# A change to a kernel

A Trainium2 kernel in Tile for eight cores. Each change is traced through the code before it is run; then its result is given, and at the end why.

## The inputs

From the reference program:

~~~python
D_MODEL = 1024
BATCH = 1
SEQ = 1024
DEPTH = 1
EPS = 1e-6
A_HEAD_DIM = 64
A_HEADS_PER_GROUP = 4
A_GROUPS = ((128, 1), (512, 4), (2048, 16))
A_HEADS = A_HEADS_PER_GROUP * len(A_GROUPS)
A_WIDTH = A_HEADS * A_HEAD_DIM
A_OUT = A_HEADS_PER_GROUP * A_HEAD_DIM
A_ROT_DIM = A_HEAD_DIM // 4
A_ROPE_THETA = 500000.0
B_HEADS = 8
B_NOPE = 64
B_ROPE = 32
B_QK = B_NOPE + B_ROPE
B_V = 64
B_Q_RANK = 512
B_KV_RANK = 256
B_ROPE_THETA = 10000.0
B_BLOCK = 128
B_OUT = B_HEADS * B_V
D_FF = 4 * D_MODEL
IN_A = 3 * A_WIDTH
IN_B = B_Q_RANK + B_KV_RANK + B_ROPE
IN_G = 2 * D_MODEL
IN_TOTAL = IN_A + IN_B + IN_G
kernel_name = "hybrid_dilated_swa_mla_block"
_drawn_inputs = setup_float32
def setup_float32(seed: int = 0) -> dict:
    key = jax.random.key(0)
    ks = jax.random.split(key, 18)
    f = jnp.float32
    def w(k, shape):
        return jax.random.normal(k, shape, f) * (shape[0] ** -0.5)
    def gain(k, n):
        return 1.0 + 0.05 * jax.random.normal(k, (n,), f)
    return {
        "x": jax.random.normal(ks[0], (BATCH, SEQ, D_MODEL), f),
        "norm_mix_pre": gain(ks[1], D_MODEL),
        "w_in": w(ks[2], (D_MODEL, IN_TOTAL)),
        "b_gate": 0.02 * jax.random.normal(ks[3], (IN_G,), f),
        "mla_q_norm": gain(ks[4], B_Q_RANK),
        "mla_w_uq": w(ks[5], (B_Q_RANK, B_HEADS * B_QK)),
        "mla_kv_norm": gain(ks[6], B_KV_RANK),
        "mla_w_ukv": w(ks[7], (B_KV_RANK, B_HEADS * (B_NOPE + B_V))),
        "w_o_a": w(ks[8], (A_OUT, D_MODEL)),
        "w_o_b": w(ks[9], (B_OUT, D_MODEL)),
        "w_out": w(ks[10], (D_MODEL, D_MODEL)),
        "norm_mix_post": gain(ks[11], D_MODEL),
        "norm_mlp_pre": gain(ks[12], D_MODEL),
        "w_ff1": w(ks[13], (D_MODEL, D_FF)),
        "w_ff2": w(ks[14], (D_FF, D_MODEL)),
        "norm_mlp_post": gain(ks[15], D_MODEL),
    }
def setup_float32(seed=0):
    import zlib
    import numpy as np
    out = dict(_drawn_inputs(seed))
    spreads = {}
    factors = {'b_gate': 8.0}
    for name, (base, spread) in spreads.items():
        noise = np.random.default_rng([zlib.crc32(name.encode()), seed]).standard_normal(out[name].shape)
        drawn = base * np.exp(spread * noise) if base else spread * noise
        out[name] = __import__('jax').numpy.asarray(drawn.astype(out[name].dtype))
    for name, factor in factors.items():
        out[name] = (out[name] * factor).astype(out[name].dtype)
    return out
def setup_inputs():
    return {k: jnp.asarray(v).astype(jnp.bfloat16) for k, v in setup_float32(0).items()}
~~~

## The kernel

This version passes the check below.

~~~python
import ml_dtypes
import numpy as np
from contextlib import ExitStack
import concourse.bass as bass
import concourse.tile as tile
from concourse import mybir
from concourse.kernels.custom_comms.operand import DstId, remote_transfer
from concourse.libnrt import PhysicalAddress, get_dma_mask_from_physical, logical_to_physical_core_id
from concourse.masks import make_identity
F32 = mybir.dt.float32
BF16 = mybir.dt.bfloat16
ACT = mybir.ActivationFunctionType
ALU = mybir.AluOpType
AX = mybir.AxisListType
P = 128
NC = 8
EPS = 1e-6
ALL = ("core_a", "core_b", "hbm")
NEG = -1.0e30
GROUPS = [list(range(NC))]
WIN = (0, 24, 56, 80)
QS = [min(max(16 * b - 8, 0), 96) for b in range(8)]
def input_shard_spec() -> dict[str, tuple]:
    return {
        "mla_w_uq": (None, ALL),
        "mla_w_ukv": (None, ALL),
        "w_ff1": (None, "hbm"),
        "w_ff2": ("hbm", None),
    }
def _tables():
    tok = np.arange(1024, dtype=np.float64)
    fa = 500000.0 ** (-(np.arange(8) * 2.0 / 16))
    fb = 10000.0 ** (-(np.arange(16) * 2.0 / 32))
    aa = (tok[:, None].astype(np.float32) * fa.astype(np.float32)[None]).astype(np.float64)
    ab = (tok[:, None].astype(np.float32) * fb.astype(np.float32)[None]).astype(np.float64)
    cs = np.concatenate(
        [np.cos(aa), np.sin(aa), 0.125 * np.cos(aa), 0.125 * np.sin(aa), np.cos(ab), np.sin(ab)], axis=1
    )
    cs = cs.reshape(128, 8, 64).transpose(1, 0, 2).astype(np.float32)
    order = (np.arange(128)[None, :] * 8 + np.arange(8)[:, None]).reshape(-1)
    sc = 96.0 ** -0.5
    ct = np.cos(ab[order]).T * sc
    st = np.sin(ab[order]).T * sc
    qt = np.concatenate([ct, ct, st, st], axis=0)
    masks = np.zeros((8, 128, 1408), np.float32)
    i = np.arange(128)
    r = np.arange(8)
    for c in range(8):
        t = 8 * i + c
        m0 = np.full((128, 8, 48), NEG)
        for j in range(4):
            ks = 8 * (WIN[j] + np.arange(48))[None, :] + r[:, None]
            tq = t[32 * j : 32 * j + 32]
            m0[32 * j : 32 * j + 32] = np.where(np.abs(tq[:, None, None] - ks[None]) <= 64, 0.0, NEG)
        masks[c, :, 0:384] = m0.reshape(128, 384)
        sub = 2 * i + c // 4
        k1 = 2 * i[:, None] + np.array([c // 4, 1 - c // 4])[None, :]
        masks[c, :, 384:640] = np.where(np.abs(sub[:, None, None] - k1.T[None]) <= 64, 0.0, NEG).reshape(128, 256)
        same = np.where((i[:, None] % 2) == (i[None, :] % 2), 0.0, NEG)
        masks[c, :, 640:768] = same
        for b in range(8):
            k0 = 8 * (16 * b + i % 16) + i // 16
            masks[c, :, 768 + 32 * b : 800 + 32 * b] = np.where(np.abs(k0[:, None] - t[None, QS[b] : QS[b] + 32]) <= 64, 0.0, NEG)
        masks[c, :, 1024:1280] = np.where(np.abs(k1[:, :, None] - sub[None, None, :]) <= 64, 0.0, NEG).reshape(128, 256)
        masks[c, :, 1280:1408] = same
    return cs, qt.astype(ml_dtypes.bfloat16), masks.astype(ml_dtypes.bfloat16)
def kernel(tc: tile.TileContext, ins: dict, outs: list) -> None:
    nc = tc.nc
    cs_np, qt_np, mk_np = _tables()
    cs_d = nc.inline_tensor(cs_np, name="rope_rows")
    qt_d = nc.inline_tensor(qt_np, name="rope_cols")
    mk_d = nc.inline_tensor(mk_np, name="band_masks")
    with ExitStack() as es:
        const = es.enter_context(tc.sbuf_pool(name="const", bufs=1))
        wp = es.enter_context(tc.sbuf_pool(name="wp", bufs=7))
        mm = es.enter_context(tc.psum_pool(name="mm", bufs=4))
        big = es.enter_context(tc.psum_pool(name="big", bufs=2))
        at = const
        def mm_tile(shape, dt=F32):
            return mm.tile(shape, dt, name="mm", tag="mm")
        def big_tile():
            return big.tile([P, 1024], F32, name="big", tag="big")
        def bc(ap, shape):
            return ap.to_broadcast(shape)
        warm = const.tile([P, 1], F32, name="warm")
        nc.vector.memset(warm[:], 0.0)
        nc.scalar.activation(warm[:], warm[:], ACT.Exp)
        es.enter_context(tc.manual_schedule(engines={mybir.EngineType.PE, mybir.EngineType.SP}))
        g_pre = const.tile([P, 8], BF16, name="g_pre")
        nc.scalar.dma_start(out=g_pre[:], in_=ins["norm_mix_pre"][:].rearrange("(p k) -> p k", k=8))
        SYNC = mybir.DependencyInfo(mybir.DependencyClass.Sync, mybir.DependencyReason.DATA)
        NOSYNC = mybir.DependencyInfo(mybir.DependencyClass.NoSync, mybir.DependencyReason.DATA)
        queue = []
        def wload(out, in_, after=None):
            d = nc.sync.dma_start(out=out, in_=in_)
            if len(queue) >= 3:
                tc.add_manual_dep(d.ins, queue[-3].ins.name, SYNC, reason="keep few weight loads in flight")
            if after is not None:
                tc.add_manual_dep(d.ins, after.ins.name, SYNC, reason="let the exchange go first")
            queue.append(d)
        win = ins["w_in"][:].rearrange("(p k) n -> p k n", k=8)
        def load_w(cols, src=win, after=None):
            t = wp.tile([P, 8, 512], BF16, name="w", tag="w")
            o = 0
            for a, b in cols:
                kk = 4 if b - a == 512 else 8
                for k in range(0, 8, kk):
                    wload(t[:, k : k + kk, o : o + b - a], src[:, k : k + kk, a:b], after)
                o += b - a
            return t
        def load_rows(src, lo, nk):
            t = wp.tile([P, 4, 1024], BF16, name="w", tag="w")
            for k in range(0, nk, 2):
                wload(t[:, k : k + 2, :], src.rearrange("(k p) n -> p k n", p=P)[:, lo + k : lo + k + 2, :])
            return t
        w_qc = wp.tile([P, 8, 512], BF16, name="w", tag="w")
        wload(w_qc[:, 0:2, :], win[:, 0:2, 2304:2816])
        pid = nc.sync.partition_id()
        x_sb = const.tile([P, 1024], BF16, name="x_sb")
        nc.sync.dma_start(out=x_sb[:], in_=ins["x"][0].rearrange("(i c) d -> i c d", c=NC)[:, bass.ds(pid, 1), :].squeeze(1))
        wload(w_qc[:, 2:5, :], win[:, 2:5, 2304:2816])
        wload(w_qc[:, 5:8, :], win[:, 5:8, 2304:2816])
        cs = const.tile([P, 64], F32, name="cs")
        nc.sync.dma_start(out=cs[:], in_=cs_d[bass.ds(pid, 1), :, :].squeeze(0))
        w_kv = load_w([(2816, 3104)])
        w_k = load_w([(768, 1280)])
        uq = const.tile([P, 4, 128], BF16, name="uq")
        ukv = const.tile([P, 2, 128], BF16, name="ukv")
        gq = const.tile([P, 4], BF16, name="gq")
        gkv = const.tile([P, 2], BF16, name="gkv")
        qtab = const.tile([P, 1024], BF16, name="qtab")
        with nc.allow_non_contiguous_dma(reason="small gains"):
            nc.sync.dma_start(out=uq[:, :, 0:96], in_=ins["mla_w_uq"][:].rearrange("(k p) n -> p k n", p=P))
            nc.sync.dma_start(out=ukv[:], in_=ins["mla_w_ukv"][:].rearrange("(k p) n -> p k n", p=P))
            nc.sync.dma_start(out=gq[:], in_=ins["mla_q_norm"][:].rearrange("(k p) -> p k", p=P))
            nc.sync.dma_start(out=gkv[:], in_=ins["mla_kv_norm"][:].rearrange("(k p) -> p k", p=P))
        nc.sync.dma_start(out=qtab[64:128, :], in_=qt_d[:, :])
        ident = const.tile([P, P], BF16, name="ident")
        make_identity(nc, ident[:])
        send_c = at.tile([P, 2, P], BF16, name="send_c")
        send_pe = at.tile([P, P], BF16, name="send_pe")
        send_q = at.tile([P, 4, P], BF16, name="send_q")
        send_k = at.tile([64, 8, P], BF16, name="send_k")
        send_v = [at.tile([P, 256], BF16, name=f"send_v{g}") for g in range(2)]
        kT = at.tile([97, 1024], BF16, name="kT")
        nc.vector.memset(kT[96:97, :], 1.0)
        k2a = at.tile([64, 4, P], BF16, name="k2a")
        v2 = at.tile([P, 4, P], BF16, name="v2")
        nc.vector.memset(v2[:, :, 64:128], 1.0)
        v1a = at.tile([P, 2, 4, P], BF16, name="v1a")
        nc.vector.memset(v1a[:, :, :, 64:128], 1.0)
        ones = const.tile([P, P], BF16, name="ones")
        nc.vector.memset(ones[:], 1.0)
        vb = at.tile([P, 8, 65], BF16, name="vb")
        nc.vector.memset(vb[:, :, 64:65], 1.0)
        pairs = const.tile([P, P], F32, name="pairs")
        for a in range(2):
            nc.vector.tensor_copy(pairs[:, 64 * a : 64 * a + 64], ident[:, 0:64])
            pairs_op = nc.vector.tensor_tensor(pairs[:, 64 * a : 64 * a + 64], pairs[:, 64 * a : 64 * a + 64], ident[:, 64:128], ALU.add)
        mhalf = const.tile([P, 1], F32, name="mhalf")
        nc.vector.memset(mhalf[:], -0.5)
        mone = const.tile([P, 1], F32, name="mone")
        nc.vector.memset(mone[:], -1.0)
        junk = const.tile([P, 1024], BF16, name="junk")
        def mean_sq(src, n, name, acc=None, scale=None, after=None):
            s = acc if acc is not None else const.tile([P, 1], F32, name=name)[:]
            w = src.shape[-1]
            op = nc.scalar.activation(junk[:, 0:w], src, ACT.Square, scale=n**-0.5 if scale is None else scale, accum_out=s)
            if after is not None:
                tc.add_manual_dep(op.ins, after.ins.name, NOSYNC, reason="the chunks first")
            return s
        def rpow(ms, name, eps):
            r = const.tile([P, 1], F32, name=name)
            t = const.tile([P, 1], F32, name=name + "_t")
            nc.gpsimd.tensor_scalar(t[:], ms, eps, None, ALU.add)
            nc.gpsimd.tensor_tensor(r[:], t[:], mhalf[:], ALU.pow)
            return r
        zeros = const.tile([P, 512], BF16, name="zeros")
        nc.gpsimd.memset(zeros[:], 0.0)
        def spin(n):
            pw = mm_tile([P, 512])
            for _ in range(n):
                nc.tensor.matmul(pw[:], lhsT=zeros[:, 0:P], rhs=zeros[:], start=True, stop=True)
        xr = const.tile([P, 8, P], BF16, name="xr")
        xT = const.tile([P, 8, P], BF16, name="xT")
        xs = const.tile([P, 1024], BF16, name="xs")
        def x_T(dst, src, b):
            pT = mm_tile([P, 4, P], BF16)
            for k in range(4):
                nc.tensor.transpose(pT[:, k, :], src[:, 4 * b + k :: 8], ident[:])
            return nc.vector.tensor_tensor(dst[:, 4 * b : 4 * b + 4, :], pT[:], bc(g_pre[:, 4 * b : 4 * b + 4].unsqueeze(2), [P, 4, P]), ALU.mult)
        spin(5)
        x_T(xr, x_sb, 0)
        xr_done = x_T(xr, x_sb, 1)
        msx = const.tile([P, 1], F32, name="msx")
        nc.gpsimd.tensor_scalar(msx[:], mean_sq(x_sb[:], 1024.0, "ssq_x"), EPS, None, ALU.add)
        rx = const.tile([P, 1], F32, name="rx")
        nc.gpsimd.tensor_tensor(rx[:], msx[:], mhalf[:], ALU.pow)
        eps_x = const.tile([P, 1], F32, name="eps_x")
        nc.gpsimd.tensor_scalar(eps_x[:], msx[:], EPS, None, ALU.mult)
        nc.gpsimd.tensor_scalar(cs[:, 32:64], cs[:, 32:64], rx[:], None, ALU.mult)
        xs_op = nc.vector.tensor_scalar(xs[:], x_sb[:], rx[:], None, ALU.mult)
        tc.add_manual_dep(xs_op.ins, xr_done.ins.name, NOSYNC, reason="the latents' chunks first")
        fillers = []
        def fill(n):
            while n > 0 and fillers:
                try:
                    next(fillers[0])
                    n -= 1
                except StopIteration:
                    fillers.pop(0)
        def finish(g):
            while g in fillers:
                fill(1)
        def queue_fill(g):
            fillers.append(g)
            return g
        def proj_steps(w, n, done):
            ps = mm_tile([P, 512])
            for k in range(8):
                nc.tensor.matmul(ps[:, 0:n], lhsT=xT[:, k, :], rhs=w[:, k, 0:n], start=(k == 0), stop=(k == 7))
                if k == 7:
                    done(ps)
                yield
        def proj(w, n):
            got = []
            for _ in proj_steps(w, n, got.append):
                pass
            return got[0]
        rt1 = at.tile([P, 128], F32, name="rt1")
        rt2 = at.tile([P, 128], F32, name="rt2")
        def rope(dst, src, heads, half, c_off, s_off):
            x4 = src.rearrange("p h (two f) -> p h two f", two=2)
            cc = bc(cs[:, c_off : c_off + half].unsqueeze(1).unsqueeze(1), [P, heads, 2, half])
            ss = bc(cs[:, s_off : s_off + half].unsqueeze(1).unsqueeze(1), [P, heads, 2, half])
            n = heads * 2 * half
            t1 = rt1[:, 0:n].rearrange("p (h two f) -> p h two f", two=2, f=half)
            t2 = rt2[:, 0:n].rearrange("p (h two f) -> p h two f", two=2, f=half)
            nc.vector.tensor_tensor(t1, x4, cc, ALU.mult)
            nc.vector.tensor_tensor(t2, x4, ss, ALU.mult)
            nc.vector.tensor_tensor(dst[:, :, 0:half], t1[:, :, 0, :], t2[:, :, 1, :], ALU.subtract)
            nc.vector.tensor_tensor(dst[:, :, half : 2 * half], t1[:, :, 1, :], t2[:, :, 0, :], ALU.add)
        ps = mm_tile([P, 512])
        for k in range(8):
            nc.tensor.matmul(ps[:], lhsT=xr[:, k, :], rhs=w_qc[:, k, :], start=(k == 0), stop=(k == 7))
            if k == 1:
                spin(2)
            if k in (4, 7):
                x_T(xT, xs, k // 5)
        rq = rpow(mean_sq(ps[:], 512.0, "ssq_q"), "rq", eps_x[:])
        qc = at.tile([P, 512], BF16, name="qc")
        nc.vector.tensor_scalar(qc[:], ps[:], rq[:], None, ALU.mult)
        ps = mm_tile([P, 512])
        for k in range(8):
            nc.tensor.matmul(ps[:, 0:288], lhsT=xr[:, k, :], rhs=w_kv[:, k, 0:288], start=(k == 0), stop=(k == 7))
        rkv = rpow(mean_sq(ps[:, 0:256], 256.0, "ssq_kv"), "rkv", eps_x[:])
        kvc = at.tile([P, 288], BF16, name="kvc")
        rope(kvc[:, 256:288].unsqueeze(1), ps[:, 256:288].unsqueeze(1), 1, 16, 32, 48)
        kv_op = nc.vector.tensor_scalar(kvc[:, 0:256], ps[:, 0:256], rkv[:], None, ALU.mult)
        kps = []
        ksteps = proj_steps(w_k, 512, kps.append)
        pT = mm_tile([P, 8, P], BF16)
        for k in range(4):
            nc.tensor.transpose(pT[:, k, :], qc[:, 128 * k : 128 * k + 128], ident[:])
        q_op = nc.vector.tensor_copy(send_q[:], pT[:, 0:4, :])
        tc.add_manual_dep(kv_op.ins, q_op.ins.name, NOSYNC, reason="the queries' latents first")
        for _ in range(4):
            next(ksteps)
        pK = mm_tile([P, 8, P], BF16)
        for k in range(2):
            nc.tensor.transpose(pK[:, k, :], kvc[:, 128 * k : 128 * k + 128], ident[:])
        nc.tensor.transpose(pK[64:96, 2, :], kvc[:, 256:288], ident[:])
        nc.vector.tensor_copy(send_c[:], pK[:, 0:2, :])
        ready = nc.vector.tensor_copy(send_pe[64:96, :], pK[64:96, 2, :])
        w_v = load_w([(1536, 2048)], after=ready)
        w_q0 = load_w([(0, 512)])
        w_2 = load_w([(512, 768), (1280, 1536)])
        masks = const.tile([P, 1408], BF16, name="masks")
        nc.sync.dma_start(out=masks[:], in_=mk_d[bass.ds(pid, 1), :, :].squeeze(0))
        w_v2 = load_w([(2048, 2304)])
        brow = const.tile([16, P], BF16, name="brow")
        nc.sync.dma_start(out=brow[:], in_=ins["b_gate"][:].rearrange("(n p) -> n p", p=P))
        w_g = [load_w([(3104 + 512 * j, 3616 + 512 * j)]) for j in range(4)]
        w_oa = load_rows(ins["w_o_a"][:], 0, 2)
        w_ob = load_rows(ins["w_o_b"][:], 0, 4)
        g_mp = const.tile([P, 1024], BF16, name="g_mp")
        nc.sync.dma_start(out=g_mp[:], in_=ins["norm_mix_post"][:].partition_broadcast(P))
        g_fp = const.tile([P, 512], BF16, name="g_fp")
        for hf in range(2):
            nc.sync.dma_start(out=g_fp[64 * hf : 64 * hf + 64, :], in_=ins["norm_mlp_post"][512 * hf : 512 * hf + 512].partition_broadcast(64))
        g_fpre = const.tile([P, 8], BF16, name="g_fpre")
        with nc.allow_non_contiguous_dma(reason="small gains"):
            nc.sync.dma_start(out=g_fpre[:], in_=ins["norm_mlp_pre"][:].rearrange("(k p) -> p k", p=P))
        w_out = [load_rows(ins["w_out"][:], 4 * j, 4) for j in range(2)]
        wf1 = ins["w_ff1"][:].rearrange("(k p) n -> p k n", p=P)
        w_f1 = [load_w([(512 * j, 512 * j + 512)], src=wf1) for j in range(4)]
        w_f2 = [load_rows(ins["w_ff2"][:], 4 * j, 4) for j in range(4)]
        def qk_rows(ps, lo, n, scale, name, coff):
            h = n // 64
            t = at.tile([P, n], BF16, name=name)
            nc.scalar.activation(t[:], ps[:, lo : lo + n], ACT.Copy, scale=scale)
            rope(t[:].rearrange("p (h e) -> p h e", e=64)[:, :, 0:16], ps[:, lo : lo + n].rearrange("p (h e) -> p h e", e=64)[:, :, 0:16], h, 8, coff, coff + 8)
            return t
        def heads_T(dst, s):
            pT = mm_tile([P, 8, P], BF16)
            n = s.shape[-1] // P
            for k in range(n):
                nc.tensor.transpose(pT[:, k, :], s[:, P * k : P * k + P], ident[:])
            nc.vector.tensor_copy(dst[0:64, 0 : 2 * n : 2, :], pT[0:64, 0:n, :])
            nc.vector.tensor_copy(dst[0:64, 1 : 2 * n : 2, :], pT[64:128, 0:n, :])
        def gather(dst, src, sem):
            inc = cc.remote_dma_broadcast_einops(dst[:].rearrange("p r s t -> p r (s t)"), src[:].rearrange("p s t -> p (s t)"), remote_sem=sem, repeat="R p f -> S p R f")
            cc.wait_inc(sem, inc, acquire=[dst[:]])
            return cc.triggers[-1]
        qa = at.tile([64, 12, P], BF16, name="qa")
        rows = {}
        def fill_q0(ps):
            rows["q0"] = qk_rows(ps, 0, 512, 0.125, "q01", 16)
        def fill_2(ps):
            rows["q2"] = qk_rows(ps, 0, 256, 0.125, "q2", 16)
            rows["k2"] = qk_rows(ps, 256, 256, 1.0, "k2", 0)
        def fill_v2(ps):
            nc.scalar.activation(v2[:, :, 0:64], ps[:, 0:256].rearrange("p (h e) -> p h e", e=64), ACT.Copy)
        gates = at.tile([P, 16, P], BF16, name="gates")
        bg = const.tile([P, 16], F32, name="bg")
        def gate_steps(j):
            if j == 0:
                pb = mm_tile([P, 16], BF16)
                nc.tensor.transpose(pb[:], brow[:], ident[0:16, 0:16])
                nc.vector.tensor_scalar(bg[:], pb[:], 0.5, None, ALU.mult)
            ps = mm_tile([P, 4, P])
            for m in range(4):
                for k in range(8):
                    nc.tensor.matmul(ps[:, m, :], lhsT=w_g[j][:, k, P * m : P * m + P], rhs=xT[:, k, :], start=(k == 0), stop=(k == 7))
                    if k == 3:
                        yield
                if m == 3:
                    for q in range(4):
                        n = 4 * j + q
                        nc.scalar.activation(gates[:, n, :], ps[:, q, :], ACT.Tanh, scale=0.5, bias=bg[:, n : n + 1])
                yield
        ev_c = at.tile([P, 8, 2, P], BF16, name="ev_c")
        ev_q = at.tile([P, 8, 4, P], BF16, name="ev_q", tag="evq")
        ev_k = at.tile([64, 8, 4, P], BF16, name="ev_k", tag="t16")
        ev_v = at.tile([P, 8, 256], BF16, name="ev_v", tag="t8")
        k1p = at.tile([64, 4, P], BF16, name="k1p")
        v1p = at.tile([P, 256], BF16, name="v1p")
        v0a = at.tile([P, 8, 4, P], BF16, name="v0a")
        for _ in ksteps:
            pass
        kT_pe = kT[64:96, :].rearrange("p (r t) -> p r t", t=P)
        ctx = ExitStack()
        cc = ctx.enter_context(tc.collective(replica_groups=GROUPS, shared_outs=[ev_c[:], kT_pe, ev_q[:], ev_k[:], ev_v[:], k1p[:], v1p[:]], sems=7))
        gather(ev_q, send_q, cc.sems[0])
        gather(ev_c, send_c, cc.sems[1])
        inc = cc.remote_dma_broadcast_einops(kT_pe, send_pe[64:96, :], remote_sem=cc.sems[2], repeat="R p f -> S p R f")
        cc.wait_inc(cc.sems[2], inc, acquire=[kT_pe])
        def gather_kv(after):
            inc = cc.remote_dma_broadcast_einops(ev_k[:].rearrange("p r s t -> p r (s t)"), send_k[:, 0:4, :].rearrange("p s t -> p (s t)"), remote_sem=cc.sems[3], repeat="R p f -> S p R f")
            tc.add_manual_dep(cc.triggers[-1].ins, after.ins.name, SYNC, reason="weights go first")
            cc.wait_inc(cc.sems[3], inc, acquire=[ev_k[:]])
            inc = cc.remote_dma_broadcast_einops(
                ev_v[:].rearrange_multi_partition("(r q) b f -> r q b f", r=8),
                send_v[0][:].rearrange_multi_partition("(b q) f -> b q f", b=8),
                remote_sem=cc.sems[4],
                repeat="R b q f -> S R q b f",
            )
            tc.add_manual_dep(cc.triggers[-1].ins, after.ins.name, SYNC, reason="weights go first")
            cc.wait_inc(cc.sems[4], inc, acquire=[ev_v[:]])
            for arm in tc.SwitchCoreId([mybir.EngineType.Pool], n=128):
                to = logical_to_physical_core_id(arm.logical ^ 4, 0, trn_type="TRN2")
                pa = PhysicalAddress.from_phys(to)
                mask = get_dma_mask_from_physical(arm.pa.phys, to)
                for sem, src, dst in ((cc.sems[5], send_k[:, 4:8, :].rearrange("p s t -> p (s t)"), k1p[:].rearrange("p s t -> p (s t)")), (cc.sems[6], send_v[1][:], v1p[:])):
                    cc.remote_dma_fused([remote_transfer(dst_ids=[DstId(rid=pa.rid, pnc=pa.pnc)], dma_engine_mask=mask, remote_sem=sem.sem, src=src, dst=dst)])
                for sem, dst in ((cc.sems[5], k1p), (cc.sems[6], v1p)):
                    cc.wait_inc(sem, bin(mask).count("1"), acquire=[dst[:]], expected_ns=3000)
        k01 = qk_rows(kps[0], 0, 512, 1.0, "k01", 0)
        spin(2)
        heads_T(send_k, k01)
        spin(2)
        g1_ = nc.vector.tensor_tensor(uq[:, :, 0:96], uq[:, :, 0:96], bc(gq[:].unsqueeze(2), [P, 4, 96]), ALU.mult)
        nc.vector.tensor_scalar(uq[:, :, 96:112], uq[:, :, 80:96], -1.0, None, ALU.mult)
        nc.vector.tensor_copy(uq[:, :, 112:128], uq[:, :, 64:80])
        g2_ = nc.vector.tensor_tensor(ukv[:], ukv[:], bc(gkv[:].unsqueeze(2), [P, 2, P]), ALU.mult)
        for g in (g1_, g2_):
            tc.add_manual_dep(g.ins, ready.ins.name, mybir.DependencyInfo(mybir.DependencyClass.NoSync, mybir.DependencyReason.DATA), reason="latents first")
        qT = at.tile([97, 1024], BF16, name="qT")
        rp = at.tile([P, 512], BF16, name="rp")
        for hf in range(2):
            sl = slice(512 * hf, 512 * hf + 512)
            if hf:
                ps = mm_tile([P, 512])
                for k in range(2):
                    for h2 in range(2):
                        nc.tensor.matmul(ps[64 * h2 : 64 * h2 + 64, :], lhsT=ukv[:, k, 0:64], rhs=ev_c[:, 4 * h2 : 4 * h2 + 4, k, :], start=(k == 0), stop=(k == 1))
                for h2 in range(2):
                    nc.scalar.activation(kT[0:64, 512 * h2 : 512 * h2 + 512], ps[64 * h2 : 64 * h2 + 64, :], ACT.Copy)
            ps = mm_tile([P, 512])
            for k in range(4):
                nc.tensor.matmul(ps[:], lhsT=uq[:, k, :], rhs=ev_q[:, 4 * hf : 4 * hf + 4, k, :], start=(k == 0), stop=(k == 3))
            nc.scalar.activation(qT[0:64, sl], ps[0:64, :], ACT.Copy, scale=96.0 ** -0.5)
            nc.vector.tensor_tensor(rp[64:128, :], ps[64:128, :], qtab[64:128, sl], ALU.mult)
            nc.vector.tensor_tensor(qT[64:96, sl], rp[64:96, :], rp[96:128, :], ALU.add)
        queue_fill(proj_steps(w_q0, 512, fill_q0))
        queue_fill(proj_steps(w_2, 512, fill_2))
        queue_fill(proj_steps(w_v2, 256, fill_v2))
        for j in range(4):
            queue_fill(gate_steps(j))
        zm = at.tile([P, 8], BF16, name="zm")
        pta = at.tile([P, 8, 1024], BF16, name="pta")
        pt = [pta[:, 4 * hf : 4 * hf + 4, :].rearrange("p a (b q) -> p (a b) q", b=2) for hf in range(2)]
        om = at.tile([P, 8, 64], BF16, name="om")
        rl = at.tile([P, 8], F32, name="rl")
        def mla_s(t):
            sp = big_tile()
            for n in range(2):
                nc.tensor.matmul(sp[:, 512 * n : 512 * n + 512], lhsT=qT[0:96, P * t : P * t + P], rhs=kT[0:96, 512 * n : 512 * n + 512], start=True, stop=True)
            return nc.vector.tensor_reduce(zm[:, t : t + 1], sp[:], axis=AX.X, op=ALU.max, negate=True)
        def mla_max(hf):
            ps = mm_tile([P, 4, P])
            for t in range(4):
                nc.tensor.matmul(ps[96:97, t, :], lhsT=zm[:, 4 * hf + t : 4 * hf + t + 1], rhs=ident[:], start=True, stop=True)
            row = ps[96:97, :, :].rearrange("p a b -> p (a b)")
            if hf == 0:
                nc.scalar.activation(qT[96:97, 0:512], row, ACT.Copy)
            else:
                nc.vector.tensor_copy(qT[96:97, 512:1024], row)
        def mla_st(hf, kt):
            ps = mm_tile([P, 512])
            nc.tensor.matmul(ps[:], lhsT=kT[:, P * kt : P * kt + P], rhs=qT[:, 512 * hf : 512 * hf + 512], start=True, stop=True)
            nc.scalar.activation(pt[hf][:, kt, :], ps[:], ACT.Exp)
        def mla_pv(hf, t, po):
            for kt in range(8):
                nc.tensor.matmul(po[:, t, 0:65], lhsT=pt[hf][:, kt, P * t : P * t + P], rhs=vb[:, kt, :], start=(kt == 0), stop=(kt == 7))
        def mla_norm(hf, po):
            nc.vector.reciprocal(rl[:, 4 * hf : 4 * hf + 4], po[:, :, 64:65].squeeze(2))
            nc.vector.tensor_tensor(om[:, 4 * hf : 4 * hf + 4, :], po[:, :, 0:64], bc(rl[:, 4 * hf : 4 * hf + 4].unsqueeze(2), [P, 4, 64]), ALU.mult)
        def mla_st2(hf, kt):
            ps = big_tile()
            for b in range(2):
                nc.tensor.matmul(ps[:, 512 * b : 512 * b + 512], lhsT=kT[:, P * (kt + b) : P * (kt + b) + P], rhs=qT[:, 512 * hf : 512 * hf + 512], start=True, stop=True)
            nc.scalar.activation(pt[hf][:, kt : kt + 2, :].rearrange("p a b -> p (a b)"), ps[:], ACT.Exp)
        mla_s(0)
        mla_s(1)
        ps = mm_tile([P, 8, 64])
        for q in range(8):
            for k in range(2):
                nc.tensor.matmul(ps[:, q, :], lhsT=ev_c[:, q, k, :], rhs=ukv[:, k, 64:128], start=(k == 0), stop=(k == 1))
        nc.scalar.activation(vb[:, :, 0:64], ps[:], ACT.Copy)
        vps = []
        vsteps = proj_steps(w_v, 512, vps.append)
        for t in (2, 3):
            for _ in range(4):
                next(vsteps)
            mla_s(t)
        for g in range(2):
            nc.scalar.activation(send_v[g][:], vps[0][:, 256 * g : 256 * g + 256], ACT.Copy)
        nc.vector.tensor_copy(v1a[:, 0, :, 0:64], send_v[1][:].rearrange("p (h e) -> p h e", e=64))
        fill(3)
        mla_max(0)
        fill(3)
        for i in range(4):
            last = mla_s(4 + i)
            if i == 1:
                gather_kv(last)
                ctx.close()
            mla_st(0, 2 * i)
            mla_st(0, 2 * i + 1)
            fill(1)
        fill(2)
        mla_max(1)
        fill(4)
        po = mm_tile([P, 4, P])
        for i in range(4):
            mla_st2(1, 2 * i)
            mla_pv(0, i, po)
            fill(1)
        mla_norm(0, po)
        fill(3)
        po = mm_tile([P, 4, P])
        for i in range(4):
            mla_pv(1, i, po)
        mla_norm(1, po)
        while "k2" not in rows:
            fill(1)
        heads_T(qa[:, 0:8, :], rows["q0"])
        pT = mm_tile([64, 8, P], BF16)
        for t in range(8):
            nc.tensor.transpose(pT[:, t, :], om[:, t, :], ident[:])
        ot = at.tile([64, 8, P], BF16, name="ot")
        nc.vector.tensor_copy(ot[:], pT[:])
        og = at.tile([64, 8, P], BF16, name="og")
        with tc.collective(replica_groups=GROUPS, shared_outs=[og[:]], sems=1) as cc:
            inc = cc.remote_dma_broadcast_einops(og[:], ot[:], remote_sem=cc.sems[0], rearrange="R p S f -> S p R f")
            cc.wait_inc(cc.sems[0], inc, acquire=[og[:]])
        fill(6)
        heads_T(qa[:, 8:12, :], rows["q2"])
        heads_T(k2a, rows["k2"])
        v0ones = nc.gpsimd.memset(v0a[:, :, :, 64:128], 1.0)
        tc.add_manual_dep(v0ones.ins, last.ins.name, NOSYNC, reason="latents first")
        k0a = at.tile([64, 4, 8, P], BF16, name="k0a", tag="evq")
        for h in range(4):
            nc.vector.tensor_copy(k0a[:, h, :, :].rearrange("p b (r q) -> p b r q", r=8), ev_k[:, :, h, :].rearrange("p r (b q) -> p b r q", b=8))
        k1 = [send_k[:, 4:8, :], k1p]
        vcopies = [nc.vector.tensor_copy(v1a[:, 1, :, 0:64], v1p[:].rearrange("p (h e) -> p h e", e=64))]
        for n in range(2):
            vcopies.append(nc.vector.tensor_copy(v0a[:, 4 * n : 4 * n + 4, :, 0:64], ev_v[:, 4 * n : 4 * n + 4, :].rearrange("p b (h e) -> p b h e", e=64)))
        mx = at.tile([P, 4], F32, name="mx")
        sj = at.tile([P, 2, 2, 384], BF16, name="sj")
        dg = at.tile([P, 4, P], BF16, name="dg")
        order = {}
        def dil_s(h):
            sp = big_tile()
            for j in range(4):
                nc.tensor.matmul(sp[32 * j : 32 * j + 32, 0:384], lhsT=qa[:, h, 32 * j : 32 * j + 32], rhs=ev_k[:, :, h, WIN[j] : WIN[j] + 48], start=True, stop=True)
            for t in range(2):
                nc.tensor.matmul(sp[:, 512 + P * t : 640 + P * t], lhsT=qa[:, 4 + h, :], rhs=k1[t][:, h, :], start=True, stop=True)
            nc.tensor.matmul(sp[:, 768:896], lhsT=qa[:, 8 + h, :], rhs=k2a[:, h, :], start=True, stop=True)
            red = nc.vector.tensor_tensor_reduce(
                sj[:, h % 2, :, :],
                sp[:].rearrange("p (b f) -> p b f", b=2)[:, :, 0:384],
                masks[:, 0:768].rearrange("p (b f) -> p b f", b=2),
                1.0, -3.0e38, ALU.add, ALU.max, mx[:, h : h + 1],
            )
            if h == 0:
                for v in vcopies:
                    tc.add_manual_dep(red.ins, v.ins.name, NOSYNC, reason="values first")
            if h:
                tc.add_manual_dep(red.ins, order["diag", h - 1].ins.name, NOSYNC, reason="heads in turn")
            order["diag", h] = nc.vector.tensor_scalar(dg[:, h, :], ident[:], mx[:, h : h + 1], -1.0, ALU.mult, ALU.mult)
        pod = [mm_tile([P, 2, P]) for _ in range(2)]
        oaT = at.tile([P, 2, P], BF16, name="oaT")
        pds = []
        def dil_st(h):
            pd = at.tile([P, 640], BF16, name="pd", tag="pd", bufs=3)
            ps = big_tile()
            for b in range(8):
                nc.tensor.matmul(ps[:, 32 * b : 32 * b + 32], lhsT=k0a[:, h, b, :], rhs=qa[:, h, QS[b] : QS[b] + 32], start=(b == 0), stop=False)
            for t in range(2):
                nc.tensor.matmul(ps[:, 256 + P * t : 384 + P * t], lhsT=k1[t][:, h, :], rhs=qa[:, 4 + h, :], start=False, stop=False)
            nc.tensor.matmul(ps[:, 512:640], lhsT=k2a[:, h, :], rhs=qa[:, 8 + h, :], start=True, stop=False)
            nc.tensor.matmul(ps[:, 512:640], lhsT=ones[:], rhs=dg[:, h, :], start=False, stop=True)
            for t in range(2):
                nc.tensor.matmul(ps[:, 256 + P * t : 384 + P * t], lhsT=ones[:], rhs=dg[:, h, :], start=False, stop=False)
            for b in range(8):
                nc.tensor.matmul(ps[:, 32 * b : 32 * b + 32], lhsT=ones[:], rhs=dg[:, h, QS[b] : QS[b] + 32], start=False, stop=(b == 7))
            order["dve", h] = nc.vector.tensor_tensor(ps[:, 0:640], ps[:, 0:640], masks[:, 768:1408], ALU.add)
            order["act", h] = nc.scalar.activation(pd[:], ps[:, 0:640], ACT.Exp)
            pds.append(pd)
        def dil_pv(h):
            pd = pds[h]
            out = pod[h // 2][:, h % 2, :]
            for t in range(2):
                nc.tensor.matmul(out, lhsT=v1a[:, t, h, :], rhs=pd[:, 256 + P * t : 384 + P * t], start=(t == 0), stop=False)
            nc.tensor.matmul(out, lhsT=v2[:, h, :], rhs=pd[:, 512:640], start=False, stop=False)
            for b in range(8):
                nc.tensor.matmul(out[:, QS[b] : QS[b] + 32], lhsT=v0a[:, b, h, :], rhs=pd[:, 32 * b : 32 * b + 32], start=False, stop=(b == 7))
        def dil_norm(h):
            pair, j = h // 2, h % 2
            rd = at.tile([64, P], F32, name="rd", tag="rd", bufs=2)
            nc.vector.reciprocal(rd[:], pod[pair][64:128, j, :])
            order["norm", h] = nc.vector.tensor_tensor(oaT[64 * j : 64 * j + 64, pair, :], pod[pair][0:64, j, :], rd[:], ALU.mult)
        obT = at.tile([P, 4, P], BF16, name="obT")
        m1 = at.tile([P, 8, P], BF16, name="m1")
        mixT = at.tile([P, 8, P], BF16, name="mixT")
        def mla_out(b):
            ps = mm_tile([P, 4, P])
            for m in range(4):
                for k in range(4):
                    n = P * (4 * b + m)
                    nc.tensor.matmul(ps[:, m, :], lhsT=w_ob[:, k, n : n + P], rhs=obT[:, k, :], start=(k == 0), stop=(k == 3))
            return nc.vector.scalar_tensor_tensor(m1[:, 4 * b : 4 * b + 4, :], gates[:, 8 + 4 * b : 12 + 4 * b, :], 1.0, ps[:], ALU.add, ALU.mult)
        dil_s(0)
        dil_s(1)
        fill(5)
        dil_st(0)
        dil_s(2)
        fill(5)
        dil_st(1)
        dil_pv(0)
        dil_norm(0)
        dil_s(3)
        fill(5)
        dil_st(2)
        dil_pv(1)
        dil_norm(1)
        fill(5)
        dil_st(3)
        dil_pv(2)
        dil_norm(2)
        ob0 = nc.vector.tensor_copy(obT[0:64, :, :], og[:, 0::2, :])
        ob1 = nc.scalar.activation(obT[64:128, :, :], og[:, 1::2, :], ACT.Copy)
        tc.add_manual_dep(ob0.ins, order["dve", 2].ins.name, NOSYNC, reason="after the dilated scores")
        tc.add_manual_dep(ob1.ins, order["act", 2].ins.name, NOSYNC, reason="after the dilated scores")
        fill(99)
        mla_out(0)
        dil_pv(3)
        dil_norm(3)
        late = mla_out(1)
        oas = [mm_tile([P, 4, P]) for _ in range(2)]
        for k, b in ((0, 0), (0, 1), (1, 0), (1, 1)):
            for m in range(4):
                n = P * (4 * b + m)
                nc.tensor.matmul(oas[b][:, m, :], lhsT=w_oa[:, k, n : n + P], rhs=oaT[:, k, :], start=(k == 0 and m == 0), stop=(k == 1 and m == 3))
        before = order["norm", 3]
        for b in range(2):
            if b:
                tc.add_manual_dep(late.ins, before.ins.name, NOSYNC, reason="parts in turn")
                before = late
            for m in (0, 2):
                n = 4 * b + m
                part = mixT[:, n : n + 2, :]
                one = nc.vector.scalar_tensor_tensor(part, gates[:, n : n + 2, :], 1.0, oas[b][:, m : m + 2, :], ALU.add, ALU.mult)
                if b + m:
                    tc.add_manual_dep(one.ins, before.ins.name, NOSYNC, reason="parts in turn")
                before = nc.vector.tensor_tensor(part, part, m1[:, n : n + 2, :], ALU.add)
        ssy = const.tile([P, 2], F32, name="ssy")
        yg = const.tile([P, 1024], F32, name="yg", tag="t8")
        h1 = const.tile([P, 1024], BF16, name="h1")
        pys = [mm_tile([P, 512]) for n in range(2)]
        for b in range(2):
            for n in range(2):
                for k in range(4 * b, 4 * b + 4):
                    nc.tensor.matmul(pys[n][:], lhsT=mixT[:, k, :], rhs=w_out[b][:, k - 4 * b, 512 * n : 512 * n + 512], start=(k == 0), stop=(k == 7))
        for n in range(2):
            sl = slice(512 * n, 512 * n + 512)
            py = pys[n]
            mean_sq(py[:], 1024.0, "", acc=ssy[:, n : n + 1])
            nc.vector.tensor_tensor(yg[:, sl], py[:], g_mp[:, sl], ALU.mult)
        sy = const.tile([P, 1], F32, name="sy")
        nc.gpsimd.tensor_scalar(sy[:], ssy[:, 1:2], ssy[:, 0:1], 4 * EPS, ALU.add, ALU.add)
        ry = const.tile([P, 1], F32, name="ry")
        ry_op = nc.gpsimd.tensor_tensor(ry[:], sy[:], mhalf[:], ALU.pow)
        hT = const.tile([P, 8, P], BF16, name="hT")
        g32 = const.tile([P, 8], F32, name="g32")
        g32_op = nc.gpsimd.tensor_copy(g32[:], g_fpre[:])
        tc.add_manual_dep(g32_op.ins, ry_op.ins.name, NOSYNC, reason="keeps the exchange's queue free")
        spin(6)
        pieces = ((0, 1), (1, 1), (2, 2), (4, 2), (6, 2))
        for lo, w in pieces:
            sl = slice(P * lo, P * lo + P * w)
            nc.vector.scalar_tensor_tensor(h1[:, sl], yg[:, sl], ry[:], x_sb[:, sl], ALU.mult, ALU.add)
        def h_chunks():
            def piece(lo, w):
                pT = mm_tile([P, 2, P], BF16)
                for k in range(w):
                    nc.tensor.transpose(pT[:, k, :], h1[:, P * (lo + k) : P * (lo + k + 1)], ident[:])
                for k in range(w):
                    c = lo + k
                    order["hT"] = nc.scalar.activation(hT[:, c, :], pT[:, k, :], ACT.Copy, scale=g32[:, c : c + 1])
            piece(*pieces[0])
            for n, (lo, w) in enumerate(pieces):
                if n + 1 < len(pieces):
                    piece(*pieces[n + 1])
                yield from range(lo, lo + w)
        mh = const.tile([P, 1], F32, name="mh")
        rm = const.tile([P, 2], F32, name="rm")
        rh2s, m2 = rm[:, 0:1], rm[:, 1:2]
        sets = ((0, 64), (64, 32), (96, 32))
        set_scale = [const.tile([P, 2], F32, name=f"set_scale{t}") for t in range(3)]
        h1r = [const.tile([P, 8 * rows], BF16, name=f"h1r{t}") for t, (lo, rows) in enumerate(sets)]
        g_fq = const.tile([P, 256], BF16, name="g_fq")
        quads = const.tile([P, P], F32, name="quads")
        def row_norm():
            nc.gpsimd.tensor_scalar(mh[:], mean_sq(h1[:], 1024.0, "ssq_h", after=order["hT"]), EPS, None, ALU.add)
            nc.gpsimd.tensor_tensor(m2, mh[:], mh[:], ALU.mult)
            nc.gpsimd.tensor_tensor(rh2s, mh[:], mone[:], ALU.pow)
            last = nc.gpsimd.tensor_scalar(rh2s, rh2s, 1.0 / 32.0, None, ALU.mult)
            for q in range(4):
                part = slice(32 * q, 32 * q + 32)
                h = 64 * (q // 2)
                one = nc.gpsimd.tensor_tensor(quads[:, part], pairs[:, 0:32], pairs[:, 32:64], ALU.add)
                tc.add_manual_dep(one.ins, last.ins.name, NOSYNC, reason="later")
                one = nc.gpsimd.tensor_copy(g_fq[part, :], g_fp[h : h + 32, 256 * (q % 2) : 256 * (q % 2) + 256])
                tc.add_manual_dep(one.ins, last.ins.name, NOSYNC, reason="later")
            for t, (lo, rows) in enumerate(sets):
                tok = slice(lo, lo + rows)
                w = 8 * rows
                for q in range(P // rows):
                    part = slice(rows * q, rows * q + rows)
                    nc.vector.tensor_copy(set_scale[t][part, :], rm[tok, :])
                    nc.vector.tensor_copy(h1r[t][part, :], h1[tok, w * q : w * q + w])
        def pair_send(cc, sem, dst, src):
            for arm in tc.SwitchCoreId([mybir.EngineType.Pool], n=128):
                to = logical_to_physical_core_id(arm.logical ^ 1, 0, trn_type="TRN2")
                pa = PhysicalAddress.from_phys(to)
                cc.remote_dma_fused(
                    [
                        remote_transfer(
                            dst_ids=[DstId(rid=pa.rid, pnc=pa.pnc)],
                            dma_engine_mask=get_dma_mask_from_physical(arm.pa.phys, to),
                            remote_sem=sem.sem,
                            src=src,
                            dst=dst,
                        )
                    ]
                )
        hP = const.tile([P, 8, P], BF16, name="hP")
        fP = const.tile([P, 1024], BF16, name="fP")
        fS = const.tile([P, 1024], BF16, name="fS")
        ffa = const.tile([P, 2, 16, P], BF16, name="ffa", tag="t16")
        ff = [ffa[:, s, :, :] for s in range(2)]
        def ff1(s, js, src, chunks=None):
            ps = [mm_tile([P, 4, P]) for _ in js]
            for k in chunks or range(8):
                for n, j in enumerate(js):
                    for m in range(4):
                        nc.tensor.matmul(ps[n][:, m, :], lhsT=w_f1[j][:, k, P * m : P * m + P], rhs=src[:, k, :], start=(k == 0 and m == 0), stop=(k == 7 and m == 3))
            for n, j in enumerate(js):
                rl_ = const.tile([P, 4, P], BF16, name="relu", tag="relu", bufs=2)
                nc.scalar.activation(rl_[:], ps[n][:], ACT.Relu)
                nc.vector.tensor_tensor(ff[s][:, 4 * j : 4 * j + 4, :], rl_[:], rl_[:], ALU.mult)
        every = pta
        cc = es.enter_context(tc.collective(replica_groups=GROUPS, shared_outs=[hP[:], fP[:], every[:]], sems=5))
        if True:
            ff1(0, (0, 1), hT, h_chunks())
            pair_send(cc, cc.sems[0], hP[:].rearrange("p k t -> p (k t)"), hT[:].rearrange("p k t -> p (k t)"))
            cc.wait_inc(cc.sems[0], 16, acquire=[hP[:]], expected_ns=3000)
            row_norm()
            ff1(0, (2,), hT)
            for j in range(4):
                ff1(1, (j,), hP)
            ff1(0, (3,), hT)
            for n in range(2):
                sl = slice(512 * n, 512 * n + 512)
                pp = mm_tile([P, 512])
                for m in range(16):
                    nc.tensor.matmul(pp[:], lhsT=ff[1][:, m, :], rhs=w_f2[m // 4][:, m % 4, sl], start=(m == 0), stop=(m == 15))
                if n == 0:
                    nc.vector.tensor_copy(fS[:, sl], pp[:])
                else:
                    nc.scalar.activation(fS[:, sl], pp[:], ACT.Copy)
            pair_send(cc, cc.sems[1], fP[:], fS[:])
            cc.wait_inc(cc.sems[1], 16, acquire=[fP[:]], expected_ns=3000)
        tiles = [every[:, :, 0:512], every[:, :, 512:768], every[:, :, 768:1024]]
        pfs = [mm_tile([P, 8 * rows]) for lo, rows in sets]
        ssfs, fgs = [], []
        def own_mm(t, lhsT, rhs, **kw):
            lo, rows = sets[t]
            w = 8 * rows
            for q in range(P // rows):
                nc.tensor.matmul(pfs[t][rows * q : rows * q + rows, :], lhsT=lhsT[:, lo : lo + rows], rhs=rhs[:, w * q : w * q + w], tile_position=(0, rows * q), **kw)
        def own_ff2(t, ms):
            for m in ms:
                own_mm(t, ff[0][:, m, :], w_f2[m // 4][:, m % 4, :], start=(m == 0), stop=False)
        def own_sum(t):
            own_mm(t, ident, fP, start=False, stop=True)
            ssfs.append(mean_sq(pfs[t][:], 1024.0, f"ssf{t}", scale=set_scale[t][:, 0:1]))
        def own_send(t):
            w = 8 * sets[t][1]
            pt_ = mm_tile([P, 1])
            nc.tensor.matmul(pt_[:], lhsT=(quads if t else pairs)[:], rhs=ssfs[t], start=True, stop=True)
            sa = const.tile([P, 1], F32, name=f"sa{t}")
            sa_op = nc.vector.tensor_scalar(sa[:], pt_[:], EPS, set_scale[t][:, 1:2], ALU.add, ALU.mult)
            ra = const.tile([P, 1], F32, name=f"ra{t}")
            nc.gpsimd.tensor_tensor(ra[:], sa[:], mhalf[:], ALU.pow)
            fg = const.tile([P, w], F32, name=f"fg{t}")
            fg_op = nc.vector.tensor_tensor(fg[:], pfs[t][:], (g_fq if t else g_fp)[:], ALU.mult)
            tc.add_manual_dep(fg_op.ins, sa_op.ins.name, NOSYNC, reason="the root's chain first")
            nc.vector.scalar_tensor_tensor(tiles[t][:, 0, :], fg[:], ra[:], h1r[t][:], ALU.mult, ALU.add)
            for arm in tc.SwitchCoreId([mybir.EngineType.Pool], n=256):
                rank = arm.logical % NC
                first = arm.logical - rank
                phys = [logical_to_physical_core_id(first + q, arm.node_id_4, trn_type="TRN2") for q in range(NC)]
                masks_to_0 = [get_dma_mask_from_physical(q, phys[0]) for q in phys]
                pa = PhysicalAddress.from_phys(phys[0])
                if rank:
                    cc.remote_dma_fused(
                        [
                            remote_transfer(
                                dst_ids=[DstId(rid=pa.rid, pnc=pa.pnc)],
                                dma_engine_mask=masks_to_0[rank],
                                remote_sem=cc.sems[2 + t].sem,
                                src=tiles[t][:, 0, :],
                                dst=tiles[t][:, rank, :],
                            )
                        ]
                    )
                else:
                    inc = sum(bin(q).count("1") for q in masks_to_0[1:])
                    cc.wait_inc(cc.sems[2 + t], inc, acquire=[tiles[t][:, 1:8, :]], expected_ns=3000)
        own_ff2(0, range(16))
        own_sum(0)
        own_ff2(1, range(4))
        own_send(0)
        own_ff2(1, range(4, 16))
        own_sum(1)
        own_ff2(2, range(6))
        own_send(1)
        own_ff2(2, range(6, 16))
        own_sum(2)
        own_send(2)
        orow = outs[0][0].rearrange("(i r) d -> i r d", r=8)
        for place in tc.Switch({mybir.EngineType.SP: pid}, NC):
            if place:
                continue
            for t, (lo, rows) in enumerate(sets):
                w = 8 * rows
                for q in range(P // rows):
                    nc.sync.dma_start(out=orow[lo : lo + rows, :, w * q : w * q + w], in_=tiles[t][rows * q : rows * q + rows, :, :])
~~~

## The check

Each version is built for the chip and then run in the instruction-level simulator with its race detector on. The run must end, and the outputs must be finite and agree with the reference within bounds. A version can fail by a data race, a semaphore race, a deadlock, NaN or inf, wrong values, a read of memory that it has not written, or a refusal by the build. The simulator fills memory that was never written with NaN and refuses most reads of bytes that still belong to an earlier tile. Tile gives a tile its slot at its first write; tiles of one tag take their slots in the order in which the code first writes them, while other ready work may be reordered; a deadlock over slots is found when the kernel is built.

## Change 1, to the kernel above

~~~diff
--- before.py
+++ after.py
@@ -657,8 +657,8 @@
         mh = const.tile([P, 1], F32, name="mh")
         rm = const.tile([P, 2], F32, name="rm")
         rh2s, m2 = rm[:, 0:1], rm[:, 1:2]
-        sets = ((0, 64), (64, 32), (96, 32))
-        set_scale = [const.tile([P, 2], F32, name=f"set_scale{t}") for t in range(3)]
+        sets = tuple((32 * t, 32) for t in range(4))
+        set_scale = [const.tile([P, 2], F32, name=f"set_scale{t}") for t in range(4)]
         h1r = [const.tile([P, 8 * rows], BF16, name=f"h1r{t}") for t, (lo, rows) in enumerate(sets)]
         g_fq = const.tile([P, 256], BF16, name="g_fq")
         quads = const.tile([P, P], F32, name="quads")
@@ -712,7 +712,7 @@
                 nc.scalar.activation(rl_[:], ps[n][:], ACT.Relu)
                 nc.vector.tensor_tensor(ff[s][:, 4 * j : 4 * j + 4, :], rl_[:], rl_[:], ALU.mult)
         every = pta
-        cc = es.enter_context(tc.collective(replica_groups=GROUPS, shared_outs=[hP[:], fP[:], every[:]], sems=5))
+        cc = es.enter_context(tc.collective(replica_groups=GROUPS, shared_outs=[hP[:], fP[:], every[:]], sems=6))
         if True:
             ff1(0, (0, 1), hT, h_chunks())
             pair_send(cc, cc.sems[0], hP[:].rearrange("p k t -> p (k t)"), hT[:].rearrange("p k t -> p (k t)"))
@@ -733,7 +733,7 @@
                     nc.scalar.activation(fS[:, sl], pp[:], ACT.Copy)
             pair_send(cc, cc.sems[1], fP[:], fS[:])
             cc.wait_inc(cc.sems[1], 16, acquire=[fP[:]], expected_ns=3000)
-        tiles = [every[:, :, 0:512], every[:, :, 512:768], every[:, :, 768:1024]]
+        tiles = [every[:, :, 256 * t : 256 * t + 256] for t in range(4)]
         pfs = [mm_tile([P, 8 * rows]) for lo, rows in sets]
         ssfs, fgs = [], []
         def own_mm(t, lhsT, rhs, **kw):
@@ -750,13 +750,13 @@
         def own_send(t):
             w = 8 * sets[t][1]
             pt_ = mm_tile([P, 1])
-            nc.tensor.matmul(pt_[:], lhsT=(quads if t else pairs)[:], rhs=ssfs[t], start=True, stop=True)
+            nc.tensor.matmul(pt_[:], lhsT=quads[:], rhs=ssfs[t], start=True, stop=True)
             sa = const.tile([P, 1], F32, name=f"sa{t}")
             sa_op = nc.vector.tensor_scalar(sa[:], pt_[:], EPS, set_scale[t][:, 1:2], ALU.add, ALU.mult)
             ra = const.tile([P, 1], F32, name=f"ra{t}")
             nc.gpsimd.tensor_tensor(ra[:], sa[:], mhalf[:], ALU.pow)
             fg = const.tile([P, w], F32, name=f"fg{t}")
-            fg_op = nc.vector.tensor_tensor(fg[:], pfs[t][:], (g_fq if t else g_fp)[:], ALU.mult)
+            fg_op = nc.vector.tensor_tensor(fg[:], pfs[t][:], g_fq[:], ALU.mult)
             tc.add_manual_dep(fg_op.ins, sa_op.ins.name, NOSYNC, reason="the root's chain first")
             nc.vector.scalar_tensor_tensor(tiles[t][:, 0, :], fg[:], ra[:], h1r[t][:], ALU.mult, ALU.add)
             for arm in tc.SwitchCoreId([mybir.EngineType.Pool], n=256):
@@ -780,22 +780,17 @@
                 else:
                     inc = sum(bin(q).count("1") for q in masks_to_0[1:])
                     cc.wait_inc(cc.sems[2 + t], inc, acquire=[tiles[t][:, 1:8, :]], expected_ns=3000)
-        own_ff2(0, range(16))
-        own_sum(0)
-        own_ff2(1, range(4))
-        own_send(0)
-        own_ff2(1, range(4, 16))
-        own_sum(1)
-        own_ff2(2, range(6))
-        own_send(1)
-        own_ff2(2, range(6, 16))
-        own_sum(2)
-        own_send(2)
+        for t in range(4):
+            own_ff2(t, range(8))
+            if t:
+                own_send(t - 1)
+            own_ff2(t, range(8, 16))
+            own_sum(t)
+        own_send(3)
         orow = outs[0][0].rearrange("(i r) d -> i r d", r=8)
         for place in tc.Switch({mybir.EngineType.SP: pid}, NC):
             if place:
                 continue
             for t, (lo, rows) in enumerate(sets):
-                w = 8 * rows
-                for q in range(P // rows):
-                    nc.sync.dma_start(out=orow[lo : lo + rows, :, w * q : w * q + w], in_=tiles[t][rows * q : rows * q + rows, :, :])
+                for q in range(4):
+                    nc.sync.dma_start(out=orow[lo : lo + rows, :, 256 * q : 256 * q + 256], in_=tiles[t][32 * q : 32 * q + 32, :, :])
~~~

### Trace

1. Hunks in order.
 - `sets` becomes (0,32), (32,32), (64,32), (96,32); `set_scale` and, through `enumerate(sets)`, `h1r` become four tiles.
 - The last collective takes `sems=6` instead of 5.
 - `tiles` becomes four 256-column views of `every`; `pfs` becomes four `mm` tiles of [128,256].
 - `own_send` always uses `quads` and `g_fq`.
 - The driver is a loop: half of set t, send of set t-1, other half, sum; then `own_send(3)`.
 - Output: four DMAs per set, 16 instead of 10.

2. Do the sets cover every row and column? With rows = 32, w = 256 and `P // rows` = 4. For t=0, q=0, `own_mm` writes `pfs[0][0:32, :]` from `lhsT[:, 0:32]` and `rhs[:, 0:256]`. For t=1, q=2 it writes `pfs[1][64:96, :]` from tokens 32:64 and columns 512:768. For t=3, q=3 it writes partitions 96:128 from tokens 96:128 and columns 768:1024. All 128 partitions of each of the four tiles are written. `tile_position=(0, rows * q)` is 0, 32, 64, 96, which matches the output's start partition, as the Trainium skill's TensorE page requires.

3. Does accumulation survive the split at m=8? The first call has m=0 with `start=True`, m=1..7 without; the second has 8..15 without; `own_sum` closes with `stop=True`. The four column tiles share a bank in four different quadrants. By the Trainium skill's PSUM page, a starting matmul clears bits only in the bank and the quadrants it writes, so q=1's start leaves q=0's sums alone. Between the halves comes the `pt_` matmul with `start=True`; PSUM tiles are padded to a bank, so it lands in another bank. The sums hold.

4. Can four `pfs` plus `pt_` exhaust the four `mm` slots? A slot is taken at first write, not in the list comprehension. First writes run pfs0, pfs1, pt0, pfs2, pt1, pfs3, pt2, pt3. The earlier `pp` tiles are freed by the `fS` copies, which `own_sum` needs only on the partner's side and which wait on no later PE work.
 - pfs0, pfs1, pt0, pfs2 may hold all four slots.
 - pt1 needs one back. pt0 is freed by `sa0`; pfs0 by its Square and `fg0`. These need pt0, ssf0, `quads` and `g_fq`, all produced before pt1's place in PE order.
 - pfs3 needs another. Live by necessity are pfs1, pfs2 and pt1; even in strict rotation pfs3 takes pfs1's slot, and `fg1` in `own_send(1)` was written before pfs3's first matmul and needs only earlier work.
 - pt2 and pt3 then find pt0's and pfs2's kind of slot, freed by `own_send(0)` and `own_send(2)`; at pt3 only pfs3 and pt3 must live.
 No slot waits on a PE instruction behind the waiter, so no cycle forms.

5. Are `quads` and `g_fq` right for set 0? `pairs[p, i]` is `ident[p, i] + ident[p, 64+i]`. Adding columns 0:32 and 32:64 gives 1 where p mod 32 = i, repeated for four column blocks. Partition 32q+i therefore gets the sum over the four quarters of token i. In the old set 0 `pairs` summed two halves; with four quarters `quads` is the needed matrix. `g_fq[32q:32q+32]` takes `g_fp` partitions from h = 0, 0, 64, 64 and columns 0, 256, 0, 256, hence gains 0, 256, 512, 768 onward. `g_fp` has all 512 columns on both halves, so each source is written. Pool produces both in `row_norm()`, which precedes the first read in the code; the reads are tracked.

6. Are `set_scale` and `h1r` complete, including the new t=3? `set_scale[3][32q:32q+32, :]` copies `rm[96:128, :]`, and `h1r[3]` copies `h1[96:128, 256q:256q+256]`. `rm` gets both columns on all partitions from `m2` and `rh2s`. Each copy has one input and starts on a quadrant boundary. The Square's scale and the `ALU.mult` by `set_scale[t][:, 1:2]` thus read written bytes. In the fused add, `fg`, `h1r[t]` and `tiles[t][:, 0, :]` are each [128,256]. `fg` has one PSUM input, the limit for VectorE.

7. Semaphores: `cc.sems[2 + t]` reaches index 5, the last of six; indices 0 and 1 serve the pair exchanges. Core 0 waits once per semaphore for the sum of `masks_to_0[1:]`, and each of seven ranks sends once per t to that semaphore. No other send of this collective targets it, so set 2's arrivals cannot satisfy set 1's wait.

8. Can Pool on core 0 block the cores in a circle? Its arm of `own_send(0)` waits for seven sends. Each sender needs its own sums and its partner's `fP`. Rank 1's `fP` comes from core 0's `pair_send(cc, cc.sems[1], ...)`. Core 0's `own_send(0)` reads `pfs[0]`, which comes from `own_sum(0)`, which needs core 0's `fP`. The code issues that `pair_send` before the wait for `fP`. Core 0's `ra1` may sit behind the wait on Pool, but no other rank needs core 0's `ra1`. The chain ends.

9. Do remote writes overlap? Column ranges 0:256, 256:512, 512:768 and 768:1024 of `every` are disjoint, and `rank` selects a separate middle index. Core 0's own result goes to index 0 and `if rank:` sends to 1..7. The last old use of `pta`, by `mla_pv`, is far earlier and `every[:]` is in `shared_outs`, as before for the same bytes.

10. Output: source `tiles[t][32q:32q+32, :, :]` is [32,8,256]; destination `orow[lo:lo+32, :, 256q:256q+256]` is [32,8,256]. Partition 32q+i, rank r maps to token 8(lo+i)+r and quarter q, matching step 2. Sixteen disjoint writes cover 128 x 8 x 1024. The source's partitions come from dim 0. The descriptors are a few hundred per DMA, far under the limit. The deleted `w` has no use left in that loop.

11. Space: `h1r` is 1024+512+512 before and 4 x 512 after; `fg` is 2048+1024+1024 before and 4 x 1024 after. Only a few [128,1] or [128,2] tiles are added, in total about a hundred bytes. A rough sum of the kernel lies near 190 KiB of about 208.

12. Weighing: no fault was found in indices, slots or counts. The riskiest new access is pfs3's first write beside the extra `pt_` tiles, closed by `fg_op` of `own_send(1)`, which precedes it and frees pfs1, with pfs0 freed earlier. What remains open is any builder limit on the longer `tc.Switch` arm, on which no printed line speaks. The forecast is that the version passes.

Verdict before the run: it passes the check (chance of passing: 88 in 100).

### Result

The version passed the check.

## Why change 1 passed

A near version read memory that it had not written, or went out of bounds:

~~~text
concourse.bass_interp.WorkerFailure: Worker process crashed during simulation: 1 (exit code 1)
Worker 1 raised ValueError: pta_416: access pattern [[262144, 4], [1024, 256], [1, 256]] at element offset 0, with 2-byte elements, spans bytes [0, 522752) of each partition, counted from the tensor's first byte there, but the tensor's bytes there are [0, 16384). On trn2 a run past the end does not wrap into the next partition: it lands on whatever is allocated after the tensor in the same one. Keep the access inside the tensor, or allocate one tensor that covers the whole range
~~~

From that version to this one:

~~~diff
--- before.py
+++ after.py
@@ -793,3 +793,4 @@
                 continue
             for t, (lo, rows) in enumerate(sets):
-                nc.sync.dma_start(out=orow[lo : lo + rows, :, :].rearrange("i r (q c) -> q i r c", q=4), in_=tiles[t].rearrange("(q i) r c -> q i r c", q=4))
+                for q in range(4):
+                    nc.sync.dma_start(out=orow[lo : lo + rows, :, 256 * q : 256 * q + 256], in_=tiles[t][32 * q : 32 * q + 32, :, :])
~~~

The place most easily broken is the output store, where a set's four column quarters lie stacked on partitions 32q to 32q+31 of `tiles[t]`. The passing version walks them with separate DMAs, `for q in range(4):` with source `tiles[t][32 * q : 32 * q + 32, :, :]`, so every access takes its partitions from dim 0 alone and its later dims stay in one row: 8 ranks at step 1024, 256 columns at step 1.

The near version used one DMA per set with `tiles[t].rearrange("(q i) r c -> q i r c", q=4)`. That puts q in dim 0 and makes i a later dim that steps whole partitions. The message prints `[[262144, 4], [1024, 256], [1, 256]]`: 262144 is 32 rows of 8192 elements, and i and r are merged into 256 steps of 1024. Read along one partition, it spans 522752 bytes where `pta` has 16384. The rule is in the message and in the Trainium skill's DMA page: later steps run inside the partition.

The other new risk, four `pfs` tiles plus `pt_` in the four `mm` slots, does no harm because each `own_send(t - 1)` needs only sums already issued on the TensorE queue.

The trace in hindsight. The forecast was right. Step 10 decided it: "The source's partitions come from dim 0" is the rule the near version broke.

Step 8 is false in "Its arm of `own_send(0)` waits for seven sends" and in "Core 0's `ra1` may sit behind the wait on Pool": `cc.wait_inc` here only declares the coming count and holds no engine; core 0's later accesses to `tiles[t][:, 1:8, :]` wait. Its conclusion stands. Step 7's wait is likewise a declaration.

Step 4's count for strict rotation is right: in the order pfs0, pfs1, pt0, pfs2, pt1, pfs3 the fourth before pfs3 is pfs1, so in strict rotation pfs3 would take pfs1's slot. Its "Live by necessity are pfs1, pfs2 and pt1" is too strong: `own_send(1)`, which reads pfs1 and pt1 for the last time, stands before pfs3's first write, so of the three only pfs2 must still live there.

Step 11's "near 190 KiB" shows no sum. The pass settles the doubt over the `tc.Switch` arm.

To carry over. When a store of quarters stacked on partitions is rewritten, check that each DMA's on-chip side takes its partitions from dim 0 only and that later dims stay inside one partition's row.
